# A change to a kernel

A Trainium2 kernel in raw Bass. Each change is traced through the code before it is run; then its result is given, and at the end why.

## The inputs

From the reference program:

~~~python
D_MODEL = 1024
BATCH = 1
SEQ = 512
DEPTH = 2
N_MIX_HEADS = 16
HEAD_DIM = D_MODEL // N_MIX_HEADS
N_HEADS_DIL = 6
DILATED_PAIRS = ((128, 1), (512, 4), (2048, 16))
N_HEADS_DIFF = 4
DIFF_QK_DIM = HEAD_DIM // 2
N_HEADS_SB = 6
D_MIX = (N_HEADS_DIL + N_HEADS_DIFF + N_HEADS_SB) * HEAD_DIM
IN_SIZES = (N_HEADS_DIL * HEAD_DIM,) * 3 + (N_HEADS_DIFF * 2 * DIFF_QK_DIM,) * 2 + (N_HEADS_DIFF * HEAD_DIM,) + (N_HEADS_SB * HEAD_DIM,) * 3
D_IN = sum(IN_SIZES)
D_FF = 2816
Q_BLOCK = 128
NORM_EPS = 1e-6
N_NORMS = 6
D_MIX_2 = D_MODEL
HG_WIDTH = D_MIX_2 // 2
HG_HEAD_DIM = 128
HG_HEADS = HG_WIDTH // HG_HEAD_DIM
HG_CHUNK = 64
NSA_WIDTH = D_MIX_2 - HG_WIDTH
NSA_HEAD_DIM = 64
NSA_HEADS = NSA_WIDTH // NSA_HEAD_DIM
NSA_KV_GROUPS = 2
NSA_HPG = NSA_HEADS // NSA_KV_GROUPS
CMP_BLOCK = 32
CMP_STRIDE = 16
CMP_HIDDEN = 128
SLC_BLOCK = 64
SLC_TOPK = 16
SLC_LOCAL = 2
WINDOW = 512
Q_BLOCK_2 = 64
N_BUCKETS = 32
MAX_DISTANCE = 128
ALPHA = (2.0 * DEPTH) ** 0.25
def setup_inputs(seed=0):
    out = dict(first_inputs(seed))
    for name, value in second_inputs(seed + 1).items():
        if name != "x":
            out[name + "_2"] = value
    return out
def setup_inputs(seed=0):
    import zlib
    import numpy as np
    out = dict(_drawn_inputs(seed))
    spreads = {}
    factors = {'diff_subln_gain': 3.321,
     'hg_lb_param_2': 4.544,
     'hg_norm_w_2': 8.0,
     'cmp_pos_k_2': 64.0,
     'cmp_pos_v_2': 47.011,
     'rel_bias_2': 8.0}
    for name, (base, spread) in spreads.items():
        noise = np.random.default_rng([zlib.crc32(name.encode()), seed]).standard_normal(out[name].shape)
        drawn = base * np.exp(spread * noise) if base else spread * noise
        out[name] = __import__('jax').numpy.asarray(drawn.astype(out[name].dtype))
    for name, factor in factors.items():
        out[name] = (out[name] * factor).astype(out[name].dtype)
    return out
~~~

## The kernel

This version passes the check below. Parts that the changes do not touch are left out, as marked.

~~~python
from contextlib import ExitStack
import math
import numpy as np
import concourse.bass as bass
from concourse import mybir
F32 = mybir.dt.float32
F32R = mybir.dt.float32r
BF16 = mybir.dt.bfloat16
ALU = mybir.AluOpType
ACT = mybir.ActivationFunctionType
AX_X = mybir.AxisListType.X
P = 128
# ... lines 13 to 50 left out
def build(nc, t):
    ctx = ExitStack()
    with ctx:
# ... lines 54 to 93 left out
        w_lo = sem("w_lo")
# ... lines 95 to 215 left out
        def landed(eng, n, i=0, per=0):
            eng.wait_ge(w_lo, i * per + (n + 1))
# ... lines 218 to 239 left out
        def load(eng, n, src, width, i=0, per=0):
            if per or n >= NSLOT:
                eng.wait_ge(w_lo, i * per + (n - NSLOT + 1))
# ... lines 243 to 270 left out
        def lo(eng, n, width=WIDE, i=0, per=0):
            if n >= total_slots[0] or per == 0 and n in by_vector:
                return
            if per == 0 and n - 1 in by_vector:
                eng.wait_ge(w_lo, n)
            eng.wait_ge(w_hi, i * per + (n + 1))
            h, l = parts_of(n, per)
            eng.tensor_tensor(l[:, 0:width], ring[:, n % NSLOT, 0:width], h[:, 0:width],
                              ALU.subtract).then_inc(w_lo, 1)
# ... lines 280 to 350 left out
        def vector_lo(eng, n):
            eng.wait_ge(w_hi, n + 1)
            eng.wait_ge(w_lo, n)
            h, l = parts_of(n)
            eng.tensor_tensor(l, ring[:, n % NSLOT, :], h, ALU.subtract).then_inc(w_lo, 1)
# ... lines 356 to 1179 left out
                eng.tensor_tensor(acc, bank[OUT_SQ[m % 2]][:, :], acc, ALU.add).then_inc(sq_used, 1)
            eng.wait_ge(early_out, KD)
            for m in range(KD):
                if m:
                    add(m - 1)
                eng.wait_ge(*tile_end(n_out + A1, B1, m, KD - 1))
                eng.tensor_tensor(yT[:, m, :], bank[4 + m % 2][:, :], early[:, m, :], ALU.add).then_inc(y_done, 1)
            eng.wait_ge(stat_ready, 4)
            eng.sem_inc(sq_used, 1)
        def pe_out(eng, n0, free, made, parts_h, parts_l):
            def col(m):
                free(eng, m)
                landed(eng, n0 + m)
                for kc in range(KD):
                    if m == 0 and made[kc]:
                        eng.wait_ge(*made[kc])
                    mm = product(eng, bank[4 + m % 2][:, :], n0 + m, kc * P, (kc + 1) * P,
                                 parts_h[kc], parts_l[kc], kc == 0, kc == KD - 1)
                mm.then_inc(slots_done, 1)
            for m in range(KD):
                col(m)
        found = {"slot_in0": 48, "slot_in1": 32, "w_hi": 4, "w_lo": 4, "slots_done": 3, "h_hi": KD, "h_ready": KD,
                 "xsq_ready": KD, "g_free": 2, "sq_used": 2, "y_done": 2}
        def start_layer(block):
            names = sorted(nsem, key=lambda name: nsem[name].num)
            cuts = [0] + [names.index([n for n in names if n in found][k]) for k in (3, 6, 9)] + [len(names)]
            def clear(eng, quarter):
                mine = names[cuts[quarter]:cuts[quarter + 1]]
                first = 0
                for k in range(1, len(mine) + 1):
                    if k == len(mine) or nsem[mine[k]].num != nsem[mine[k - 1]].num + 1:
                        eng.sem_clear(range(nsem[mine[first]].num, nsem[mine[k - 1]].num + 1))
                        first = k
                for name in mine:
                    if name in found:
                        eng.sem_inc(nsem[name], found[name])
            @block.sync
            def _(sp):
                clear(sp, 0)
            @block.scalar
            def _(act):
                clear(act, 1)
            @block.vector
            def _(dve):
                clear(dve, 2)
            @block.gpsimd
            def _(pool):
                clear(pool, 3)
        onehot, rb, rows8 = mix[0:33, 0:640], mix[0:33, 640:648], mix[0:8, 648:1288]
        def bias_table(first, count, step):
            return bass.AP(tensor=t["spread"].tensor, offset=first * 640 + P - 1,
                           ap=[[NSA * 640 - 1, P], [step * 640, count], [1, S]])
        spares.add(2)
        ahead.add(1)
        by_vector.update((0, 1))
        def pe_first(eng):
            def high(n, kc, v, first=False):
                return eng.matmul(bank[JOINT_BANKS[n]][:, :], parts_of(n)[0][:, kc * P:(kc + 1) * P], v[:, kc, :],
                                  start=first, stop=False, skip_group_check=True)
            def low(n, kc):
                return eng.matmul(bank[JOINT_BANKS[n]][:, :], parts_of(n)[1][:, kc * P:(kc + 1) * P], hH[:, kc, :],
                                  start=False, stop=(kc == KD - 1), skip_group_check=True)
            eng.wait_ge(w_hi, 1)
            for kc in range(KD + 1):
                if kc < KD:
                    eng.wait_ge(h_hi, kc + 1)
                    high(0, kc, hH, kc == 0)
                if kc:
                    if kc == 1:
                        landed(eng, 0)
                    eng.wait_ge(h_ready, kc)
                    high(0, kc - 1, hL)
                    mm = low(0, kc - 1)
            mm.then_inc(slots_done, 1)
            for n in (1, 2):
                eng.wait_ge(w_hi, n + 1)
                for kc in range(KD):
                    high(n, kc, hH, kc == 0)
                    high(n, kc, hL)
                landed(eng, n)
# ... lines 1260 to 1266 stand in the diff
                    if m < 2:
                        load(sp, m, t["first"][m, :, :], WIDE)
                    sp.dma_start(xT[:, 2 * m:2 * m + 2, :], t["xT"][:, 2 * m:2 * m + 2, :]).then_inc(x_in[m], 16)
                sp.wait_ge(c_done, 2)
                sp.dma_start(t["row"], rows8).then_inc(w_in1, 16)
                sp.dma_start(mats[:, :, :], t["mats"]).then_inc(par_in, 16)
                for n in range(2, 5):
                    load(sp, n, t["first"][n, :, :], WIDE)
                sp.wait_ge(w_in1, 16)
                sp.dma_start(t["spread"], t["row"].unsqueeze(0).broadcast_to([P, NSA, 640])).then_inc(bias_out, 16)
                slot_sem(sp, 4)
            @block.tensor
            def _(pe):
                pe.wait_ge(tab_in, 48)
                for n, c in enumerate((0, 320)):
                    pe.matmul(bank[4 + n][0:8, 0:320], rb, onehot[:, c:c + 320], start=True, stop=True).then_inc(c_out, 1)
                pe_first(pe)
            @block.scalar
            def _(act):
                act.dma_start(onehot, t["onehot"]).then_inc(tab_in, 16)
                act.dma_start(rb[0:32, :], t["rel_bias"]).then_inc(tab_in, 16)
                act.dma_start(rb[32:33, :], t["one8"]).then_inc(tab_in, 16)
                act.dma_start(gnext, t["gfirst"]).then_inc(x_in[0], 16)
                act.preload_act_table_set(EXP_LN)
                hi(act, 0)
                for m in range(KD):
                    if m == 2:
                        hi(act, 1)
                    act.wait_ge(x_in[m // 2], 16 if m // 2 else 32)
                    act.activation(hH[:, m, :], xT[:, m, :], ACT.Copy, scale=gnext[:, m:m + 1]).then_inc(h_hi, 1)
                hi(act, 2)
                for m in range(KD):
                    act.activation(yT[:, m, :], xT[:, m, :], ACT.Square).then_inc(xsq_ready, 1)
                hi(act, 3)
            @block.vector
            def _(dve):
                for n, c in enumerate((0, 320)):
                    dve.wait_ge(c_out, n + 1)
                    dve.tensor_copy(rows8[:, c:c + 320], bank[4 + n][0:8, 0:320]).then_inc(c_done, 1)
                dve.wait_ge(w_hi, 1)
                dve.tensor_tensor(parts_of(0)[1], ring[:, 0, :], parts_of(0)[0], ALU.subtract).then_inc(w_lo, 1)
                for m in range(KD):
                    rest(dve, 0, m, gnext)
                vector_lo(dve, 1)
                dve.wait_ge(par_in, 16)
                dve.tensor_copy(matsb[:, 0, :], ident)
                dve.tensor_copy(matsb[:, 1, :], mats[:, MASK, :])
                dve.tensor_copy(negR[:, 0, :], negL)
                dve.tensor_copy(negR[:, 1, :], negones)
            @block.gpsimd
# ... lines 1317 to 1323 stand in the diff
        n_ffn0, n_in = 0, FFN_SLOTS
        n_out = n_in + N_IN
        n_ffn1 = n_out + KD
        n_next = n_ffn1 + FFN_SLOTS
        total_slots[0] = n_next + 4
        spares.update((2, n_ffn1 + 2))
        by_vector.update((n_in - 1, n_in, n_in + 1, n_in + 2, n_in + 3, n_ffn1 + 2, n_ffn1 + 3, n_next + 2, n_next + 3))
        ahead.update((1, n_in, n_ffn1 + 1, n_next + 1))
        def place(v, k):
            return v[:, k:k + 2, :].rearrange("p c s -> p (c s)")
        placed.update({n_in + 1: (place(guL, 4), place(guL, 6), n_in - 2),
                       n_in + 2: (place(guH, 5), place(guH, 7), n_in - 1),
                       n_ffn1: (place(guH, 16), place(guH, 18), n_out + A1),
                       n_next: (place(guH, 0), place(guH, 2), n_next - 2),
                       n_next + 2: (place(guH, 4), place(guH, 6), n_next - 2)})
# ... lines 1339 to 1345 stand in the diff
                    sp.dma_start(small[:, 98:100], of_layer(layer, "subg")).then_inc(par_in, 16)
                    sp.dma_start(lam_in[:, 0:129], of_layer(layer, "lam")).then_inc(par_in, 16)
                    sp.dma_start(gnext, of_layer(layer, "gnext")).then_inc(par_in, 16)
                    stream(sp, layer, t["w8_1"], 5, A - 5, n_ffn0 + 5, WIDE)
                    stream_down(sp, layer, t["down_1"], 0, n_ffn0 + A)
                    stream(sp, layer, t["w8_1"], A, 4, n_in, WIDE)
                    sp.wait_ge(slots_done, n_in)
                    sp.dma_start(tab1, t["table1"]).then_inc(tab_in, 16)
                    stream(sp, layer, t["w8_1"], A + 4, N_IN + KD - 4, n_in + 4, WIDE)
                    stream(sp, layer, t["w8_1"], A + N_IN + KD, A, n_ffn1, WIDE)
                    stream_down(sp, layer, t["down_1"], B, n_ffn1 + A)
                    stream(sp, layer, t["next_1"], 0, 5, n_next, WIDE)
                    slot_sem(sp, n_next + 4)
                @block.tensor
                def _(pe):
                    pe_ffn(pe, 0, n_ffn0, 0, rms_free(0), stat=0, halves=0)
                    pe_proj_T(pe, n_in, 0, T_FIRST, T_IN, h0=8, stat=1)
                    pe_proj_N(pe, n_in + T_FIRST, V_BANKS[0], after={2: (ln_ready, 3), 3: (r_steps, 1)})
                    pe.wait_ge(tp_free, T_FIRST)
                    pe_proj_N(pe, n_in + T_FIRST + 4, V_BANKS[1], taken=(0, 1, 2, 3))
                    pe_soft(pe)
                    pe_stick(pe)
                    pe_out1(pe)
                    pe_stat_out(pe, 1, 1, 4, 7)
                    pe_ffn(pe, 1, n_ffn1, 16, rms_free(2), stat=2)
                    pe_stat_out(pe, 2, 0, 4, 3)
                    joint_of(pe, n_next, 24, JOINT_BANKS if layer < DEPTH - 1 else (0, 2, 7))
                @block.scalar
                def _(act):
                    act_ffn(act, 0, 0, n_ffn0, 0, halves=True)
                    act.wait_ge(par_in, 64)
                    act_leave_halves(act, n_in - 1, n_in, 0, 1, gcol[:, 16:24])
                    hi(act, n_in + 4)
                    act.wait_ge(stat_ready, 3)
                    act.activation(rlog, bank[3][:, 0:NT], ACT.Ln, bias=EPS_RMS).then_inc(r_steps, 1)
                    act_root(act, 2, EPS_RMS)
                    act.wait_ge(r_steps, 1)
                    act.activation(rcol, rlog, ACT.Exp, scale=-0.5).then_inc(r_steps, 1)
                    act_hi(act, n_in + 5, T_FIRST + 5)
                    act.wait_ge(seq, 4)
                    act.activation(lamtmp[:, 2:4], lamtmp[:, 0:2], ACT.Exp).then_inc(par_ready, 1)
                    act_soft(act)
                    act_stick(act)
                    act_out1(act)
                    act_root(act, 3, EPS_RMS)
                    act_split(act, 8, gcol[:, 32:40], n_ffn1 + 3)
                    act_ffn(act, 1, 2, n_ffn1, 4)
                    act_split(act, 16, gnext, n_next + 3)
                @block.vector
                def _(dve):
                    sum_x_squares(dve, 0)
                    dve.wait_ge(par_in, 64)
                    dve.tensor_scalar(ghalf, gcol, 0.5, None, ALU.mult).then_inc(seq, 1)
                    dve.tensor_tensor(lamprod, lam_in[:, 0:64].rearrange("p (a n) -> p a n", a=2),
                                      lam_in[:, 64:128].rearrange("p (a n) -> p a n", a=2), ALU.mult).then_inc(seq, 1)
                    dve.wait_ge(seq, 2)
                    dve.tensor_reduce(lamtmp[:, 0:2], lamprod, AX_X, ALU.add).then_inc(seq, 1)
                    dve.tensor_scalar(subg, subg, small[:, 99:100], None, ALU.mult).then_inc(seq, 1)
                    dve.wait_ge(seq, 4)
                    dve.wait_ge(rs_ready, 1)
                    dve_ffn(dve, 0, n_ffn0, True)
                    dve_ys(dve, 0, halves=True)
                    vector_lo(dve, n_in - 1)
                    vector_lo(dve, n_in)
                    dve_leave_halves(dve, n_in, 0, 1, ghalf[:, 8:16], 8, gcol[:, 16:24])
                    vector_lo(dve, n_in + 3)
                    sum_x_squares(dve, 1)
                    dve.wait_ge(rs_ready, 3)
                    for j in range(T_FIRST):
                        dve_proj_T(dve, j)
                    dve.wait_ge(r_steps, 2)
                    dve_proj_N(dve, n_in + T_FIRST, V_BANKS[0], V1[:, :, 0:512], scale=rcol)
                    dve_proj_N(dve, n_in + T_FIRST + 4, V_BANKS[1], V1[:, :, 512:1024], scale=rcol)
                    dve.wait_ge(par_ready, 1)
                    dve.tensor_tensor(lamtmp[:, 4:5], lamtmp[:, 3:4], lamtmp[:, 2:3], ALU.subtract).then_inc(seq, 1)
                    dve.wait_ge(seq, 5)
                    dve.tensor_scalar(negcol, lamtmp[:, 4:5], lam_in[:, 128:129], None, ALU.subtract).then_inc(seq, 1)
                    dve.wait_ge(seq, 6)
                    dve.wait_ge(tab_in, 16)
                    dve_soft(dve)
                    dve_stick(dve)
                    dve_out1(dve)
                    dve_post(dve, 3, 8, gcol[:, 24:32], n_ffn1 + 2, 16, gcol[:, 32:40])
                    sum_x_squares(dve, 2)
                    dve.wait_ge(rs_ready, 5)
                    dve_ffn(dve, 1, n_ffn1, True)
                    dve_ys(dve, 2)
                    dve_post(dve, 5, 16, ghalf[:, 40:48], n_next + 2, 24, gnext)
                @block.gpsimd
                def _(pool):
                    pool_ffn(pool, n_ffn0)
                    los(pool, n_in + 2, n_out + 2)
# ... lines 1438 to 1444 stand in the diff
        sc = Layout(mix, MW)
        sc.take(16 * S)
        forget_at = sc.at
        LF = sc.take(2048).rearrange("p (b n) -> p b n", b=NT)
        HV = sc.take(2048).rearrange("p (b n) -> p b n", b=NT)
        tab2 = mix[:, forget_at:forget_at + NSA * S].rearrange("p (h s) -> p h s", h=NSA)
        span_at = sc.at
        span = sc.take(1024)
        levels = sc.take(1024).bitcast(mybir.dt.int32)
        par = sc.take(64 + 128 + 1)
        posk, posv, w2k, w2v = par[:, 0:32], par[:, 32:64], par[:, 64:128], par[:, 128:192]
        gwcol = par[:, 192:193]
        g1, b1, g2, b2 = (small[:, 8 * n:8 * n + 8] for n in range(4))
        flags = sc.take(4)
        vg = sc.take(NT * VG).rearrange("p (b n) -> p b n", b=NT)
        gate = sc.take(NT * 24).rearrange("p (b n) -> p b n", b=NT)
        chid = sc.take(128).rearrange("p (k n) -> p k n", k=2)
        kcmp = sc.take(32)
        vcmp = sc.take(128)
        valid = sc.take(1)
        sc.at = -(-sc.at // 8) * 8
        both_at = sc.at
        winK = sc.take(32 * NCMP).rearrange("p (i n) -> p i n", i=16)
        winV = sc.take(32 * NCMP).rearrange("p (i n) -> p i n", i=16)
        w1k = yflat[:, 0:2048].rearrange("p (i n) -> p i n", i=16)
        w1v = yflat[:, 2048:4096].rearrange("p (i n) -> p i n", i=16)
        sc.at = both_at
        kN = sc.take(2048).rearrange("p (b n) -> p b n", b=NT)
        kT = sc.take(2048).rearrange("p (h s) -> p h s", h=HG)
        t_at = sc.at
        QR = sc.take(2 * LEVELS * P).rearrange("p (r l s) -> p r l s", r=2, l=LEVELS)
        KL = sc.take(1792).rearrange("p (r l s) -> p r l s", r=2, l=LEVELS)
        spanR = at("spanR", M + sc.at, [P, 1024], F32R)
        sc.take(1024)
        scs = sc.take(256).rearrange("p (r s) -> p r s", r=2)
        ST = sc.take(512).rearrange("p (r s) -> p r s", r=4)
        T1 = mix[:, t_at:t_at + 2048].rearrange("p (b n) -> p b n", b=NT)
        T2 = mix[:, t_at + 2048:t_at + 4096].rearrange("p (b n) -> p b n", b=NT)
        logA, logB = kT[:, 0, :], kT[:, 1, :]
        lbp0, lbp1 = T2[:, 2, :], T2[:, 3, :]
        E = yflat[:, 0:2048].rearrange("p (r n) -> p r n", r=2)
        QI = yflat[:, 3584:4096].rearrange("p (r s) -> p r s", r=4)
        KDE = yflat[:, 2048:3584].rearrange("p (b n) -> p b n", b=3)
        def wide(v):
            return v.unsqueeze(1).broadcast_to([P, NT, 512])
        def step(ins, count):
            ins.then_inc(count, 1)
        def dve_forget(eng):
            eng.wait_ge(slots_done, n_in2 + 3)
            step(eng.tensor_tensor(T1[:, 0, :], lbp1, lbp0, ALU.subtract), f_dve)
            dve_windows(eng, 1)
            eng.wait_ge(f_act, 3)
            step(eng.scalar_tensor_tensor(T1[:, 1, :], T1[:, 0, :], 0.0, T1[:, 1, :], ALU.max, ALU.add), f_dve)
            eng.wait_ge(f_dve, 2)
            step(eng.tensor_scalar(logB, T1[:, 1, :], flags[:, 1:2], None, ALU.mult), f_dve)
            step(eng.tensor_tensor(T1[:, 2, :], T1[:, 0, :], T1[:, 1, :], ALU.subtract), f_dve)
            eng.wait_ge(f_dve, 4)
            step(eng.tensor_scalar(logA, T1[:, 2, :], flags[:, 0:1], flags[:, 2:3], ALU.mult, ALU.add), f_dve)
            eng.wait_ge(f_dve, 5)
        def dve_forget_gates(eng):
            eng.wait_ge(f_act, 6)
            step(eng.scalar_tensor_tensor(T2, LF, 0.0, T1, ALU.min, ALU.subtract), f_dve)
            eng.wait_ge(f_dve, 6)
            step(eng.tensor_tensor(T2, T2, wide(logB), ALU.add), f_dve)
            eng.wait_ge(f_dve, 7)
            eng.wait_ge(c_hid, 1)
            step(eng.tensor_tensor(kN, T2, LF, ALU.subtract), f_dve)
            step(eng.tensor_tensor(T1, wide(logA), T2, ALU.subtract), f_dve)
            eng.wait_ge(f_dve, 9)
            step(eng.tensor_tensor(LF, wide(logA), T2, ALU.max), f_dve)
        def dve_forget_last(eng):
            eng.wait_ge(f_act, 10)
            eng.wait_ge(f_dve, 10)
            step(eng.tensor_tensor(LF, LF, T1, ALU.add), f_dve)
        def act_forget(eng, n):
            if n in (1, 2, 4, 5, 9):
                eng.wait_ge(f_act, n)
            if n == 0:
                eng.wait_ge(f_dve, 1)
                step(eng.activation(T1[:, 1, :], T1[:, 0, :], ACT.Abs), f_act)
# ... lines 1525 to 2219 left out
            eng.tensor_tensor(yT[:, KD - 1, :], bank[5][:, :], yT[:, KD - 1, :], ALU.add).then_inc(y_done, 1)
        norm_rs = bank[4][:, :]
        def pool_low(eng, q, h0):
            for m in range(KD):
                eng.wait_ge(h_hi, h0 + m + 1)
                eng.wait_ge(x_ready, 8 * q + m + 1)
                eng.tensor_tensor(hL[:, m, :], xT[:, m, :], hH[:, m, :], ALU.subtract).then_inc(h_ready, 1)
        mean = sq[:, 1, :]
        SUB_BY_POOL = range(4, KD)
        def pool_centre(eng):
            eng.wait_ge(mean_kept, 2)
            for m in SUB_BY_POOL:
                eng.tensor_tensor(yT[:, m, :], yT[:, m, :], mean, ALU.subtract).then_inc(centred, 1)
        def dve_ln(eng, q, g, last=False):
            def sub(m):
                if m == KD - 1:
                    eng.wait_ge(y_done, 8 * q + 8 + 2)
                eng.tensor_tensor(yT[:, m, :], yT[:, m, :], bank[6][:, :], ALU.subtract).then_inc(sub_ready, 1)
            def scale(m):
                if last and m in SUB_BY_POOL:
                    eng.wait_ge(centred, m - SUB_BY_POOL[0] + 1)
                else:
                    eng.wait_ge(sub_ready, 8 * q + m + 1)
                eng.scalar_tensor_tensor(yT[:, m, :], yT[:, m, :], g[:, m:m + 1], norm_rs,
                                         ALU.mult, ALU.mult).then_inc(t_ready, 1)
            eng.wait_ge(*((mean_kept, 2) if last else (e_sq, q + 1)))
            sub(0)
            eng.wait_ge(e_sq, q + 1)
            eng.wait_ge(v_ready, q + 1)
            eng.tensor_tensor(rs, bank[7][:, :], lnv, ALU.subtract).then_inc(var_ready, 1)
            sub(1)
            sub(2)
            eng.wait_ge(rs_ready, q + 1)
            scale(0)
            for m in range(KD):
                if m + 3 < (SUB_BY_POOL[0] if last else KD):
                    sub(m + 3)
                if m + 1 < KD:
                    scale(m + 1)
        def act_square(eng, q, m):
            if q == 0:
                eng.wait_ge(y_done, m + 3)
            else:
                eng.wait_ge(c_ready, CENTERED.index(m) + 1)
            if m >= 2:
                eng.wait_ge(c_sum, 7 * q + m - 1)
            eng.activation(bank[SQ_BANK[m % 2]][:, :], yT[:, m, :], ACT.Square).then_inc(c_sq, 1)
        def act_x_scaled(eng):
            eng.activation(yT[:, KD - 1, :], xT[:, KD - 1, :], ACT.Copy, scale=ALPHA).then_inc(x_scaled, 1)
        def act_ln(eng, q, b, third, last=False):
            eng.wait_ge(y_done, 8 * q + 8 + 2)
            eng.activation(sq[:, 0, :], yT[:, KD - 1, :], ACT.Square).then_inc(c_sq, 1)
            eng.wait_ge(e_ready, q + 1)
            if last:
                eng.activation(mean, bank[6][:, :], ACT.Copy).then_inc(mean_kept, 1)
                eng.wait_ge(mean_kept, 2)
            eng.activation(lnv, mean if last else bank[6][:, :], ACT.Square).then_inc(e_sq, 1)
            hi(eng, third)
            eng.wait_ge(var_ready, q + 1)
            eng.activation(lnv, rs, ACT.Ln, bias=EPS_LN).then_inc(ln_ready, 1)
            eng.wait_ge(ln_ready, q + 1)
            eng.activation(norm_rs, lnv, ACT.Exp, scale=-0.5).then_inc(rs_ready, 1)
            for m in range(KD):
                eng.wait_ge(t_ready, 8 * q + m + 1)
                if not last:
                    eng.activation(hH[:, m, :], yT[:, m, :], ACT.Identity, bias=b[:, m:m + 1]).then_inc(h_hi, 1)
                eng.activation(xT[:, m, :], yT[:, m, :], ACT.Identity, bias=b[:, m:m + 1]).then_inc(x_ready, 1)
        n_in2, n_vg = 0, 16
        n_out2 = 28
        n_ffn2 = n_out2 + KD
        n_next2 = n_ffn2 + FFN_SLOTS
        total_slots[0] = n_next2 + 4
        spares.clear()
        spares.update((2, n_ffn2 + 2, n_next2 + 2))
        placed.clear()
        by_vector.clear()
        ahead.clear()
        ahead.update((1, n_ffn2 + 1, n_next2 + 1))
        widths += [WIDE] * n_vg + [c * VG for c in VG_ROWS]
        for layer in range(DEPTH):
# ... lines 2300 to 2306 stand in the diff
                    sp.dma_start(par, of_layer(layer, "par2")).then_inc(par_in, 16)
                    sp.dma_start(small[:, 0:32], of_layer(layer, "ln2")).then_inc(par_in, 16)
                    sp.dma_start(flags, of_layer(layer, "flags")).then_inc(par_in, 16)
                    sp.dma_start(T2[:, 2:4, :], of_layer(layer, "lbp")).then_inc(par_in, 16)
                    sp.dma_start(valid, t["valid"]).then_inc(par_in, 16)
                    sp.dma_start(w1k, of_layer(layer, "w1k")).then_inc(w_in1, 16)
                    sp.dma_start(w1v, of_layer(layer, "w1v")).then_inc(w_in1, 16)
                    stream(sp, layer, t["w8_2"], 6, 2, n_in2 + 6, WIDE)
                    sp.dma_start(mix[:, span_at:span_at + 2048], t["table2"]).then_inc(span_in, 16)
                    stream(sp, layer, t["w8_2"], 8, 8, n_in2 + 8, WIDE)
                    for k, c in enumerate(VG_ROWS):
                        load(sp, n_vg + k, t["vg_2"][bass.ds(layer, 1), k, :, 0:c * VG].rearrange("a p n -> (a p) n"), c * VG)
                    stream(sp, layer, t["w8_2"], 16, 10, n_in2 + 20, WIDE)
                    sp.wait_ge(slots_done, n_out2)
                    sp.wait_ge(bias_out, 16)
                    sp.dma_start(early[:, 6:8, :], bias_table(0, 2, 4)).then_inc(tab_first, 16)
                    sp.wait_ge(ho_ready, HU)
                    for h in (1, 5):
                        sp.dma_start(tab2[:, h:h + 3, :], bias_table(h, 3, 1)).then_inc(tab_rest, 16)
                    stream(sp, layer, t["w8_2"], 26, KD - 2 + A, n_out2 + 2, WIDE)
                    stream_down(sp, layer, t["down_2"], 0, n_ffn2 + A)
                    if last:
                        for m in range(KD):
                            sp.wait_ge(x_ready, 8 + m + 1)
                            sp.dma_start(t["out"][:, m:m + 1, :], xT[:, m:m + 1, :]).then_inc(io, 16)
                        sp.wait_ge(io, 16 * KD)
                    else:
                        stream(sp, layer, t["next_2"], 0, 5, n_next2, WIDE)
                        slot_sem(sp, n_next2 + 4)
                @block.tensor
                def _(pe):
                    pe_proj_N(pe, n_in2 + 3, (1, 3, 4, 5))
                    pe_compress(pe)
                    pe_turn(pe, 3)
                    pe_compress_out(pe)
                    for j in range(4, T2_EARLY - 1):
                        pe_turn(pe, j)
                    pe.wait_ge(vp_free, 4)
                    pe_hgrn_turn(pe)
                    pe_turn(pe, T2_EARLY - 1)
                    pe_hgrn_suffix(pe)
                    pe.wait_ge(k_back, HG)
                    pe_proj_N(pe, n_in2 + 12, HV_BANKS)
                    pe.wait_ge(tp_free, T2_EARLY)
                    pe.wait_ge(suf_exp, 3)
                    pe_proj_N(pe, n_vg, VG_BANKS, VG, VG_ROWS, taken=(0, 0, 5, 6),
                              between={0: lambda eng: pe_decays(eng, 0), 1: lambda eng: pe_decays(eng, 1)})
                    pe_hgrn(pe)
                    pe_nsa(pe)
                    pe_out2(pe)
                    pe_layer_norm(pe, 0)
                    pe_ffn(pe, 0, n_ffn2, 8, ln_free(1), norm=1)
                    pe_layer_norm(pe, 1, not last)
                    if not last:
                        joint_of(pe, n_next2, 16, (0, 2, turn_bank(2)))
                @block.scalar
                def _(act):
                    hi(act, n_in2 + 4)
                    for j in range(3):
                        act_turn(act, j)
                    act.preload_act_table_set(EXP_LN)
                    hi(act, n_in2 + 5)
                    for n in range(3):
                        act_forget(act, n)
                    act_hi(act, n_in2 + 6, 3)
                    for n in range(3, 6):
                        act_forget(act, n)
                    act_compress(act)
                    act.preload_act_table_set(EXP_LN)
                    for j in range(3, T2_EARLY):
                        act_turn(act, j)
                        hi(act, n_in2 + T2_SLOT[j] + 2)
                        for n in FORGET_AT.get(j, ()):
                            act_forget(act, n)
                        if j == T2_EARLY - 2:
                            act_hgrn_turn(act)
                    act_hgrn_suffix(act)
                    act.wait_ge(tp_free, T2_EARLY)
                    for h in range(HG):
                        act.activation(projT[:, HGT + h, :], projT[:, HGT + h, :], ACT.Silu).then_inc(silu_g, 1)
                    act.preload_act_table_set(EXP_LN)
                    act_hi(act, n_in2 + 14, 5)
                    act_decayed(act, 0)
                    hi(act, n_in2 + 19, width(n_in2 + 19))
                    act_decayed(act, 1)
                    act_hi(act, n_in2 + 20, 2)
                    act.wait_ge(vp_free, 12)
                    act.activation(gate, vg[:, :, 256:280], ACT.Exp, scale=-1.0).then_inc(gate_ready, 1)
                    act_hgrn(act)
                    act_nsa(act)
                    hi(act, n_out2 + 5)
                    for m in range(KD - 1):
                        act_square(act, 0, m)
                        if m % 2:
                            hi(act, n_out2 + 6 + m // 2)
                        if m == KD - 3:
                            hi(act, n_ffn2 + 1)
                    act_ln(act, 0, b1, n_ffn2 + 2)
                    act_silu(act, 0, n_ffn2)
                    act_x_scaled(act)
                    act_down(act, n_ffn2 + A, lambda m, i, per: None, act_squares)
                    act_ln(act, 1, b2, n_next2 + 2, last)
                    hi(act, n_next2 + 3)
                @block.vector
                def _(dve):
                    dve.wait_ge(par_in, 80)
                    dve_windows(dve, 0)
                    dve_forget(dve)
                    dve_proj_N(dve, n_in2 + 3, (1, 3, 4, 5), LF)
                    dve_forget_gates(dve)
                    dve_compress(dve)
                    dve_forget_last(dve)
                    dve_hgrn_keys(dve)
                    dve_decay_parts(dve)
                    dve_proj_N(dve, n_in2 + 12, HV_BANKS, HV)
                    dve.memset(scs[:, :, :], 0.0).then_inc(c_zero, 1)
                    for u in range(2):
                        dve_queries(dve, u)
                    dve_proj_N(dve, n_vg, VG_BANKS, vg, VG, len(VG_ROWS))
                    dve.wait_ge(span_in, 16)
                    dve_hgrn(dve)
                    dve_nsa(dve)
                    for m in range(KD):
                        if m == KD - 1:
                            add_square(dve, 0, m - 1)
                        dve_out2(dve, m)
                        if 0 < m < KD - 1:
                            add_square(dve, 0, m - 1)
                    dve_ln(dve, 0, g1)
                    dve_ffn(dve, 0, n_ffn2, False)
                    dve_sum(dve, 1, n_ffn2 + A, 3, 0)
                    add_output(dve, 0)
                    with dve.Fori(0, 2) as i:
                        for m in (1, 2):
                            dve_sum(dve, 1, n_ffn2 + A, 3, m, i, 2)
                            add_output(dve, m, i, 2)
                    dve_sum(dve, 1, n_ffn2 + A, 3, SHIFT - 1)
                    add_output(dve, SHIFT - 1)
                    dve_shifted(dve, n_ffn2 + A)
                    dve_ln(dve, 1, g2, last)
                @block.gpsimd
                def _(pool):
                    los(pool, 4, n_in2 + 22)
                    pool_hgrn(pool)
                    los(pool, n_out2 + 2, n_ffn2 + 3)
                    pool_low(pool, 0, 8)
                    pool_ffn(pool, n_ffn2)
                    if last:
                        pool_centre(pool)
                    else:
                        lo(pool, n_next2 + 2)
# ... lines 2458 to 2464 stand in the diff
def constants():
    p = np.arange(P)[:, None]
    c = np.arange(S)[None, :]
    dist = p + (S - P) - c
    count = (dist <= 128).astype(np.int64) + (dist % 4 == 0) + (dist % 16 == 0)
    mult = np.where((dist >= 0) & (count > 0), count, 1)
    dil = [np.where((dist >= 0) & (count > 0), sl * dist - np.log(mult), BIG) for sl in alibi(DIL)]
    dif = [np.where(dist >= 0, sl * dist, BIG) for sl in alibi(DIFF)]
    table1 = np.stack(dil + dif, 1).reshape(P, -1).astype(np.float32)
    j, k = np.arange(P)[:, None], np.arange(P)[None, :]
    mats = np.zeros((7, P, P), np.float32)
    mats[0] = -1.0
    mats[1] = 1.0 / D
    mats[2] = (j // DH == k // DH) / DH
    mats[3] = -1.0 * (j >= k)
    mats[4] = np.eye(P)
    mats[5] = j > k
    mats[6] = np.where(j >= k, -BIG, 0.0)
    return table1, np.ascontiguousarray(mats.transpose(1, 0, 2))
def columns(w):
    k, n = w.shape
    return w.reshape(k // P, P, n // P, P).transpose(2, 1, 0, 3).reshape(n // P, P, k)
def rows(w, width, per):
    k, n = w.shape
    return w.reshape(k // P // per, per, P, width).transpose(0, 2, 1, 3).reshape(-1, P, per * width)
def parts(v, counts, w):
    out = np.zeros((len(counts), P, WIDE), v.dtype)
    k = 0
    for i, c in enumerate(counts):
        out[i, :, 0:c * w] = v[k:k + c].transpose(1, 0, 2).reshape(P, c * w)
        k += c
    return out
def down(w):
    return np.concatenate([parts(w[:, m * P:(m + 1) * P].reshape(KF, P, P), DOWN, P) for m in range(KD)])
def split_out(w, k):
    c = columns(w).reshape(KD, P, KD, P).transpose(0, 2, 1, 3)
    return np.concatenate([v.reshape(-1, 8, P, P).transpose(0, 2, 1, 3).reshape(-1, P, WIDE)
                           for v in (c[:, :k], c[:, k:])])
def gate_up(g, u):
    return np.stack([columns(g), columns(u)], 1).reshape(2 * KF, P, WIDE)
def by_partition(v):
    return v.reshape(-1, KD, P).transpose(2, 0, 1).reshape(P, -1)
def laid_out(x, norm_gains, w_ffn_gate, w_ffn_up, w_ffn_down, w_in, w_out, diff_lambda, diff_subln_gain, **second):
    a = {}
    a["xT"] = x[0].T.reshape(KD, P, S).transpose(1, 0, 2)
    a["table1"], a["mats"] = constants()
    w8, w11 = [], []
    for l in range(DEPTH):
        c = np.cumsum([0, 384, 384, 384, 256, 256, 256, 384, 384, 384])
        part = [w_in[l][:, c[i]:c[i + 1]] for i in range(9)]
        qk = np.concatenate([part[i] for i in (0, 1, 3, 4, 6, 7)], 1)
        v = np.concatenate([part[i] for i in (2, 5, 8)], 1)
        turns = columns(qk)[list(T_ORDER)]
        w8 += [gate_up(w_ffn_gate[l, 0], w_ffn_up[l, 0]), turns[:T_FIRST], rows(v[:, :512], 512, 2),
               rows(v[:, 512:], 512, 2), turns[T_FIRST:], split_out(w_out[l], 5), gate_up(w_ffn_gate[l, 1], w_ffn_up[l, 1])]
        w11 += [down(w_ffn_down[l, 0]), down(w_ffn_down[l, 1])]
    a["w8_1"] = np.concatenate(w8).reshape(DEPTH, -1, P, WIDE)
    a["down_1"] = np.concatenate(w11).reshape(DEPTH, -1, P, WIDE)
    a["gfirst"] = by_partition(norm_gains[0, 0])
    a["gnext"] = np.stack([by_partition(norm_gains[l, 0]) for l in range(1, DEPTH)] + [np.ones((P, KD), np.float32)])
    a["gains1"] = np.stack([by_partition(norm_gains[l]) for l in range(DEPTH)])
    init = [0.8 - 0.6 * math.exp(-0.3 * l) for l in range(DEPTH)]
    lam = diff_lambda[:, [0, 2, 1, 3], :].reshape(DEPTH, 1, 128)
    tail = np.array(init, np.float32).reshape(DEPTH, 1, 1)
    a["lam"] = np.broadcast_to(np.concatenate([lam, tail], 2), (DEPTH, P, 129))
    gain = np.concatenate([diff_subln_gain] * 2, 1)[:, :, None]
    keep = np.broadcast_to(np.array([1.0 - i for i in init], np.float32).reshape(DEPTH, 1, 1), (DEPTH, P, 1))
    a["subg"] = np.concatenate([gain, keep], 2)
    laid_out_2(a, **second)
    a["first"] = a["w8_1"][0, 0:5]
    a["next_1"] = np.stack([a["w8_1"][l, 0:5] for l in range(1, DEPTH)] + [a["w8_2"][0, 0:5]])
    a["next_2"] = np.stack([a["w8_2"][l, 0:5] for l in range(1, DEPTH)] + [a["w8_2"][0, 0:5]])
    return {k: np.ascontiguousarray(v) for k, v in a.items()}
def bucket(n):
    exact = 16
    nf = np.maximum(n, 1).astype(np.float32)
    large = exact + (np.log(nf / np.float32(exact)) / np.float32(math.log(128 / exact)) * np.float32(16)).astype(np.int32)
    return np.where(n < exact, np.maximum(n, 0), np.minimum(large, 31))
def constants_2():
    x = np.arange(640)
# ... lines 2545 to 2605 left out
~~~

## The check

Each version is built for the chip and then run in the instruction-level simulator with its race detector on. The run must end, and the outputs must be finite and agree with the reference within bounds. A version can fail by a data race, a semaphore race, a deadlock, NaN or inf, wrong values, a read of memory that it has not written, or a refusal by the build. The simulator fills memory that was never written with NaN and refuses most reads of bytes that still belong to an earlier tile.

## Change 1, to the kernel above

~~~diff
--- before.py
+++ after.py
@@ -1260,7 +1260,7 @@
                 for kc in range(KD):
                     mm = low(n, kc)
                 mm.then_inc(slots_done, 1)
-        with nc.Block() as block:
+        with nc.Block(no_gpsimd_drain=True) as block:
             @block.sync
             def _(sp):
                 for m in range(4):
@@ -1317,7 +1317,7 @@
             def _(pool):
                 los(pool, 2, 4)
         by_vector.clear()
-        with nc.Block() as block:
+        with nc.Block(no_gpsimd_drain=True) as block:
             start_layer(block)
         FFN_SLOTS = 2 * KF + 3 * KD
         A, B = 2 * KF, 3 * KD
@@ -1339,7 +1339,7 @@
         def of_layer(layer, name):
             return t[name][bass.ds(layer, 1), :, :].rearrange("a p n -> (a p) n")
         for layer in range(DEPTH):
-            with nc.Block() as block:
+            with nc.Block(no_gpsimd_drain=True) as block:
                 @block.sync
                 def _(sp):
                     sp.dma_start(small[:, 0:48], of_layer(layer, "gains1")).then_inc(par_in, 16)
@@ -1438,7 +1438,7 @@
                     pool_diff(pool)
                     los(pool, n_out + 2, n_ffn1 + 2)
                     pool_ffn(pool, n_ffn1)
-            with nc.Block() as block:
+            with nc.Block(no_gpsimd_drain=True) as block:
                 start_layer(block)
         HQ, HGT, NQ, KCM, VCM, KSL, KWI = 0, 4, 8, 12, 13, 14, 15
         yflat = yT[:, :, :].rearrange("p c s -> p (c s)")
@@ -2300,7 +2300,7 @@
             last = layer == DEPTH - 1
             if last:
                 total_slots[0] = n_next2
-            with nc.Block() as block:
+            with nc.Block(no_gpsimd_drain=True) as block:
                 @block.sync
                 def _(sp):
                     stream(sp, layer, t["w8_2"], 5, 1, n_in2 + 5, WIDE)
@@ -2458,7 +2458,7 @@
                         pool_low(pool, 1, 16)
                         lo(pool, n_next2 + 3)
             if not last:
-                with nc.Block() as block:
+                with nc.Block(no_gpsimd_drain=True) as block:
                     start_layer(block)
 def alibi(n):
     return 2.0 ** (-8.0 * np.arange(1, n + 1, dtype=np.float32) / np.float32(n))
~~~

### Trace

1. Each hunk replaces `nc.Block()` by `nc.Block(no_gpsimd_drain=True)`. No buffer, bank, shape or index changes. What is touched is the end of each block on GpSimd.
- 1260: the prologue block. Pool runs `los(pool, 2, 4)` and touches `ring`, the low parts, `w_hi` and `w_lo`.
- 1317: the first `start_layer`. Pool runs `clear(pool, 3)`.
- 1339: the first-half layer blocks. Pool runs `pool_ffn`, `los`, `pool_diff`, `los` and `pool_ffn(pool, n_ffn1)`.
- 1438: `start_layer` after each of those.
- 2300: the second-half layer blocks. Pool ends with `lo`, `pool_low`, `lo`, or with `pool_centre` when `last`.
- 2458: `start_layer` when `not last`.

2. Does the build accept the keyword? The definition of `Block` is not printed, and the Trainium skill does not say what the flag skips. No new operand or instruction appears in the kernel text. The steps below test the strictest reading: at block end nothing waits for Pool's engine to go idle. The Trainium skill, "PSUM — Partial Sum Buffer", states that sequencer instructions wait only for dispatch of earlier engine instructions, while a drain waits for idle. So every trailing Pool compute instruction whose semaphore the next block clears needs a semaphore wait or an explicit drain ahead of that clear.

3. Does Pool have DMAs outstanding? Every printed `dma_start` is on `sp` or `act`. The bodies of `pool_ffn`, `pool_diff` and `pool_hgrn` are left out. In the printed lines, Pool has no descriptor work to drain.

4. Prologue tail. `los` is left out, and `los(pool, 2, 4)` has two readings. The constant `found["w_lo"] = 4` means four low parts exist when the next block starts. Vector makes slots 0 and 1 (`by_vector.update((0, 1))`), each with `then_inc(w_lo, 1)`, reaching 2. Pool therefore makes slots 2 and 3, reaching 3 and 4. This agrees with `hi(act, 0)` to `hi(act, 3)` and `"w_hi": 4`.

5. Who waits for those increments?
- Slot 2: `lo` waits `w_lo >= 2` because `n - 1 in by_vector`, then `w_hi >= 3`. PE's `landed(eng, 2)` waits `w_lo >= 3`, so it is covered.
- Slot 3: `pe_first` handles only n = 0, 1, 2, and its largest wait is `w_lo >= 3`.
- `load(sp, 4, ...)` waits only if `n >= NSLOT`, and then for `4 - NSLOT + 1`, which is below 4 for any ring of two or more slots.
- `slot_sem(sp, 4)` is left out. It is the one line that might wait for `w_lo >= 4`.

The printed lines thus leave the completion of `lo(pool, 3)` to the block's end.

6. What follows if that end does not wait? `start_layer` runs `sem_clear` over `w_lo`, then `sem_inc(w_lo, 4)`. An increment from slot 3 arriving after the clear would give 5. `landed(eng, 4)` would then pass early, and the clear would be unordered with the increment: a semaphore race. If the clear came after it, the value would be right, but `landed(eng, 3)` would be met by the `sem_inc` alone, and PE's read of the low part would have no edge from Pool's write. `lo(pool, 3)` starts after `hi(act, 3)`, the last Scalar instruction, so it runs late in the block. The suspicion stays open and depends on what the flag removes.

7. The `start_layer` blocks. Pool issues only `sem_clear` and `sem_inc`, which are sequencer instructions with nothing in the datapath. The block's closing barrier follows them in Pool's stream. Of their own, these blocks leave nothing to drain.

8. First-half layers. The last Pool work is `pool_ffn(pool, n_ffn1)`. The tail slots `n_next + 2` and `n_next + 3` are in `by_vector`, so Vector produces them. PE's `landed` waits cover the FFN slots, and `joint_of` runs later still. Pool's tail is consumed within the block, for both layer 0 and layer 1.

9. Second half, layer 0.
- `lo(pool, n_next2 + 2)` is consumed by `joint_of`, whose body is left out.
- `pool_low(pool, 1, 16)` raises `h_ready` eight times for the same `joint_of`.
- `lo(pool, n_next2 + 3)` is the analogue of slot 3. Only `slot_sem(sp, n_next2 + 4)` could cover it before `start_layer` clears `w_lo`. This is the exposure of step 6 again.

10. Second half, layer 1. `pool_centre` increments `centred` for m = 4 to 7. `scale(m)` waits for `centred >= 1, 2, 3, 4`. The outputs follow through `t_ready` and `x_ready`, and `sp.wait_ge(io, 16 * KD)` waits for 128. This tail is fully ordered.

11. Weighing. No fault is certain from the printed lines. Four hunks close on the kernel's own waits or hold no datapath work. The riskiest access is `lo(pool, 3)` in the prologue, with `lo(pool, n_next2 + 3)` as its twin. No printed line closes it. It rests on the block's closing barrier or on `slot_sem`, both unprinted. A semaphore race on `w_lo` ranks first among possible faults and a data race on the low part second. Both need the flag to remove ordering of Pool's compute completion, which no printed line establishes. The forecast is a pass, with moderate confidence.

Verdict before the run: it passes the check (chance of passing: 66 in 100).

### Result

The version failed with a semaphore race.

~~~text
SemaphoreRace: Activation (I-300) clears semaphore 103:w_lo from 4 to 0 but is not ordered after these increments of it, which may then land after it:
  Pool (I-271) (incremented it to 4)
~~~

## Trying a fix

Step 6 found it: Activation (I-300) is the clear of `w_lo`, and Pool (I-271), raising it to 4, is slot 3 of `los(pool, 2, 4)`. Pool must wait for that completion before the block's end. Step 9's twin, `lo(pool, n_next2 + 3)`, needs the same.

~~~diff
--- before.py
+++ after.py
@@ -1317,4 +1317,5 @@
             def _(pool):
                 los(pool, 2, 4)
+                pool.wait_ge(w_lo, 4)
         by_vector.clear()
         with nc.Block(no_gpsimd_drain=True) as block:
@@ -2458,4 +2459,5 @@
                         pool_low(pool, 1, 16)
                         lo(pool, n_next2 + 3)
+                        pool.wait_ge(w_lo, n_next2 + 4)
             if not last:
                 with nc.Block(no_gpsimd_drain=True) as block:
~~~

Each wait counts every increment of `w_lo` in its block, so Pool reaches the closing barrier only after the last low part has landed, and the clear follows that barrier. The totals, 4 and `n_next2 + 4`, match one increment per slot, so no deadlock is expected. The remaining risk is another semaphore raised by Pool in a left-out helper and awaited by nobody, or a barrier that leaves Pool out. Both seem less likely than a pass. Chance of passing: 84 in 100.

The patched version passed the check.

The pass confirms that ordering Pool's completion before the clear of `w_lo` cures the race; the patched version was not run on a chip. All six flags stay. Given up is what the flag let Pool skip at two block ends: it again waits there for its last low part. The wait after `lo(pool, n_next2 + 3)` was not tested alone, so the twin race is unproven.

## Why change 1 failed

The rule comes from the message: a clear must be ordered after every earlier increment of the semaphore. The GpSimd drain at the end of `nc.Block()` supplied that order in the passing kernel, and `no_gpsimd_drain=True` removes it.

On a chip, a late increment would leave 5 instead of 4, and PE's wait for slot 4's low part would pass early (timing-dependent, not run).

The trace in hindsight. Steps 5 and 6 found the fault, and their counts hold. Step 11 dropped it: "Both need the flag to remove ordering of Pool's compute completion, which no printed line establishes." That abandoned step 2's own reading, "nothing waits for Pool's engine to go idle", which the flag's name suggests.

Step 11 left `lo(pool, 3)` to the closing barrier or `slot_sem`. `found` argued against a wait by `slot_sem`, though it says nothing of the barrier. `"slots_done": 3` beside `"w_lo": 4` shows slot 3 unconsumed at the block's end. The 48 + 32 = 80 of `slot_in0` and `slot_in1` equals five loads of 16, so `slot_sem(sp, 4)` likely waits on slot 4's DMA, not on `w_lo`.

The message objects to missing order, whatever the timing. Step 8's "Pool's tail is consumed within the block" rests on the unprinted `pool_ffn` and `joint_of`. The patched version adds no wait in the first-half blocks and passed, which agrees with step 8.

To carry over. When a change removes an engine's drain at a block's end, compare the last value that engine raises on each semaphore with the highest wait on it inside the block. If no wait reaches that value, nothing else orders the last increment before the block's end, and the next block clears the semaphore, forecast a semaphore race.
